# A change to a kernel

A Trainium2 kernel in raw Bass. Each change is traced through the code before it is run; then its result is given, and at the end why.

## The inputs

From the reference program:

~~~python
D_MODEL = 1024
BATCH = 1
SEQ = 256
DEPTH = 2
GRID_W = 64
CTX_LEN = 256
A_WIDTH = D_MODEL // 4
A_GROUPS = 4
A_GDIM = A_WIDTH // A_GROUPS
CHUNK = 128
B_HEAD_DIM = 64
B_HEADS = (D_MODEL // 2) // B_HEAD_DIM
B_KV_HEADS = B_HEADS // 4
B_WIDTH = B_HEADS * B_HEAD_DIM
WINDOW = 128
BLOCK = 128
C_V_DIM = 64
C_QK_DIM = C_V_DIM // 2
C_HEADS = (D_MODEL // 4) // C_V_DIM
C_WIDTH = C_HEADS * C_V_DIM
Q_BLOCK = 128
MIX_WIDTH = A_WIDTH + B_WIDTH + C_WIDTH
PROJ_SIZES = (2 * A_WIDTH, B_WIDTH, B_KV_HEADS * B_HEAD_DIM, B_KV_HEADS * B_HEAD_DIM,
              C_HEADS * 2 * C_QK_DIM, C_HEADS * 2 * C_QK_DIM, C_WIDTH)
PROJ_WIDTH = sum(PROJ_SIZES)
D_FF = 256 * ((8 * D_MODEL // 3 + 255) // 256)
CONV_W = 3
ROPE_BASE = 10000.0
EPS = 1e-6
CHUNK_2 = 64
LEFT_CHUNKS = 8
BAND_CHUNKS = LEFT_CHUNKS + 1
N_HEADS = 16
HEAD_DIM = D_MODEL // N_HEADS
REL_CLIP = 128
LRU_WIDTH = ((4 * D_MODEL // 3 + 127) // 128) * 128
N_LRU_BLOCKS = 16
LRU_C = 8.0
CONV_WIDTH = 4
def setup_inputs(seed=0):
    out = dict(first_inputs(seed))
    for name, value in second_inputs(seed + 1).items():
        if name != "x":
            out[name + "_2"] = value
    return out
def setup_inputs(seed=0):
    import zlib
    import numpy as np
    out = dict(_drawn_inputs(seed))
    spreads = {}
    factors = {'b_ada': 3.143,
     'norm1_g': 8.0,
     'norm2_g': 8.0,
     'a_bs': 8.0,
     'b_qnorm': 8.0,
     'b_knorm': 8.0,
     'b_sink': 8.0,
     'c_qnorm': 8.0,
     'c_knorm': 8.0,
     'c_lam': 8.0,
     'c_subln': 8.0,
     'conv_b': 8.0,
     'lru_gate_a_b_2': 45.411,
     'lru_gate_x_b_2': 8.0,
     'kv_norm_g_2': 6.483,
     'kv_ada_b_2': 8.0,
     'k_norm_g_2': 8.0,
     'q_norm_g_2': 8.0,
     'rel_bias_2': 3.048,
     'lru_conv_b_2': 4.896}
    for name, (base, spread) in spreads.items():
        noise = np.random.default_rng([zlib.crc32(name.encode()), seed]).standard_normal(out[name].shape)
        drawn = base * np.exp(spread * noise) if base else spread * noise
        out[name] = __import__('jax').numpy.asarray(drawn.astype(out[name].dtype))
    for name, factor in factors.items():
        out[name] = (out[name] * factor).astype(out[name].dtype)
    return out
~~~

## The kernel

This version passes the check below. Parts that the changes do not touch are left out, as marked.

~~~python
from contextlib import ExitStack
import math
import numpy as np
import concourse.bass as bass
from concourse import mybir
F32 = mybir.dt.float32
F32R = mybir.dt.float32r
BF16 = mybir.dt.bfloat16
ALU = mybir.AluOpType
ACT = mybir.ActivationFunctionType
AX = mybir.AxisListType.X
P = 128
D = 1024
# ... lines 14 to 23 left out
EPS = 1e-6
NEG = -1e30
# ... lines 26 to 50 left out
CONST = {"ident": 0, "ones": 128, "mask": 256, "cb": 512, "sb": 640, "cc": 768, "sc": 832}
NCONST = 896
# ... lines 53 to 64 left out
MODTYPE = ["shift", "scale", "gate", "shift", "scale", "gate"]
def vec_base(stage):
    return {"L0": 0, "L1": 6, "M0": 12, "KV": 18, "M1": 20}[stage]
def make_units():
# ... lines 69 to 73 left out
        st = f"L{l}"
        full, own = (4, 4) if l == 0 else (4, 2)
        for n, (name, nt) in enumerate([("cq", own), ("ck", full), ("av", own), ("au", own), ("bq0", own),
                                        ("bkv", full), ("bq1", own), ("cv", full)]):
# ... lines 78 to 102 left out
    for n in range(4):
        add("q", "M1", n, KD, 256, 256, nt=2)
    for n in range(4):
        add("out", "M1", n, KD, 256, 256)
    mlp("M1")
# ... lines 108 to 111 left out
WARM_TURN = {("L1", "cq"): 3, ("L1", "bq0"): 3, ("M1", "q"): 4}
UNITS = make_units()
# ... lines 114 to 122 left out
def make_program():
    prog = [("norm", 0, "L0", 512)]
    n = 1
    for st in ("L0", "L1", "M0", "KV", "M1"):
        for u in UNITS:
# ... lines 128 to 130 left out
            if st in ("L0", "L1"):
                if key == ("out", 0):
                    prog.append(("attn", st))
# ... lines 134 to 148 left out
            if st == "M1":
                if key == ("q", 0):
                    prog.append(("norm", 7, "M1", 256))
                if key == ("out", 0):
                    prog.append(("attn", "M1"))
                if key == ("w1", 0):
                    prog.append(("norm", 8, "M1", 256))
# ... lines 156 to 158 left out
FEEDS = {("out", "L0"): 1, ("down", "L0"): 2, ("out", "L1"): 3, ("down", "L1"): 4, ("lend", "M0"): 5,
         ("w2", "M0"): 6, ("out", "M1"): 8}
# ... lines 161 to 170 left out
def ada_plan():
# ... lines 172 to 178 left out
    out, at = [], 8
# ... lines 180 to 185 left out
    for st in ("L0", "L1", "M1"):
# ... lines 187 to 207 left out
def attention_steps(st):
    out = []
    if st == "M1":
        for t in range(2):
            for hg in range(2):
                for q in range(2):
                    h0 = hg * 8 + q * 4
                    out.append(dict(kind="m", t=t, grp=("m", t, hg), last=q == 1, slots=[q * 4 + n for n in range(4)],
# ... lines 216 to 219 left out
    for kind in "cb":
        for t in range(4 if st == "L0" else 2):
            kts = [0, 1, 2, 3] if t < 2 else [2, 3]
            for q in range(4):
                x = dict(kind=kind, t=t, grp=(kind, t), last=q == 3, k0=128 * kts[0], nk=128 * len(kts))
# ... lines 225 to 232 left out
class Counts:
    def __init__(self, known, sems):
        self.known, self.sems, self.seen, self.n = known, sems, {}, {}
    def tick(self, name, key, by=1):
        self.n[name] = self.n.get(name, 0) + by
        assert (name, key) not in self.seen, (name, key)
        self.seen[name, key] = self.n[name]
        self.last = self.sems[name], self.n[name]
        return self.sems[name], by
    def link(self, name):
        self.n[name] = self.n.get(name, 0) + 1
        self.last = self.sems[name], self.n[name]
        return self.sems[name], 1
    def has(self, name, key):
        return (name, key) in self.known
    def at(self, name, key):
        if not self.known:
            return self.sems[name], 1
        return self.sems[name], self.known[name, key]
# ... lines 252 to 255 left out
SEMAPHORES = ["small", "x_in", "hi", "lo", "low", "silu_dve", "raw_used", "raw_split", "unit", "pm_act", "pm_dve", "aux", "aux_act", "aux_dve",
              "silu_c", "mod", "sq", "sqadd", "sqadd_dve", "sumsq", "sd", "rinv", "rspread", "xr", "hhi", "hlo", "xres",
              "zsq", "zss", "zsd", "z", "ztr", "vcopy", "gel", "avn", "mixm", "othi", "otlo",
              "negm", "rec", "p", "pt_act", "pt_dve", "ptr", "pv", "snk", "snkx", "o", "ocs", "ocr", "ocss", "ocsd", "ocn",
              "cv1", "cvd", "silu", "prod", "ghi", "glo", "lg", "lx", "lxd", "lr", "la", "lm", "ls", "lh", "ly", "zn", "adap", "score", "sadd", "cstdma", "rowsdma", "mixdma", "biasdma", "cmb",
              "act_chain", "dve_chain", "pool_chain", "outd", "prep", "prepa"]
def build(nc, A, known):
    with ExitStack() as stack:
        sems = {n: stack.enter_context(nc.semaphore("s_" + n)) for n in SEMAPHORES}
        raw_in = [stack.enter_context(nc.semaphore(f"s_raw{n}")) for n in range(RAW)]
        C = Counts(known, sems)
        tick, at = C.tick, C.at
# ... lines 268 to 303 left out
        cst = sb("cst", NCONST)
        mod = sb("mod", NVEC * 16)
# ... lines 306 to 309 left out
        zst = sb("zst", 2 * 3 * 32)
        eps = sb("eps", 2)
# ... lines 312 to 321 left out
        ident = cst[:, 0:128]
        ones = cst[:, 128:256]
# ... lines 324 to 343 left out
        def aux(key, a=0, n=512):
            b = C.noted("bank", key)
# ... lines 346 to 357 left out
        def finish_at(st, n):
            return n - last_c(st) - LO if st != "M1" else -1
# ... lines 360 to 401 left out
        def moving(u):
            if u["st"] == "M1" and u["kind"] in ("w1", "w2"):
# ... lines 404 to 410 left out
        def wide(u):
            return u["st"] == "M1" and (u["kind"] == "w2" or u["kind"] == "w1" and u["i"] >= LAST_ADA + 2)
# ... lines 413 to 416 left out
        def ptiles(st):
            pts = [zu[:, n * 1024:n * 1024 + 1024] for n in range(2)] if st != "M1" else [zu2[:, :], T[:, 1024:2048]]
# ... lines 419 to 429 left out
        NTOK = {"L0": 4, "L1": 2, "M1": 2}
        groups = {}
        for s in ("L0", "L1", "M1"):
# ... lines 433 to 436 left out
        def _(sp):
            sp.dma_start(feat[:, :], A["feat"]).then_inc(*tick("small", "feat", 16))
            sp.dma_start(cst[:, :], A["cst"]).then_inc(*tick("cstdma", 0, 16))
# ... lines 440 to 456 left out
            for c in range(KD):
                sp.wait_ge(*at("xres", ("M1", "last", c)))
# ... lines 459 to 466 left out
        def rotate(pool, u):
            def link(ins):
                ins.then_inc(*C.link("pool_chain"))
                pool.wait_ge(*C.last)
# ... lines 471 to 485 left out
            for t in range(2):
                zz = view(z[:, t * 256:t * 256 + w], "p (g a h f) -> p g a h f", a=2, h=2, f=f)
                ss = view(sw[:, t * w:(t + 1) * w], "p (g a h f) -> p g a h f", a=2, h=2, f=f)
                sn = view(cst[:, stb + t * d:stb + (t + 1) * d], "p (a h f) -> p a h f", a=2, h=2)
                for h in range(2):
                    pool.tensor_tensor(ss[:, :, :, h, :], zz[:, :, :, 1 - h, :],
                                      sn[:, :, h, :].unsqueeze(1).to_broadcast([P, g, 2, f]), ALU.mult)\
                        .then_inc(*C.link("pool_chain"))
            pool.wait_ge(*C.last)
            for t in range(2):
                zg = view(z[:, t * 256:t * 256 + w], "p (g d) -> p g d", d=d)
                ins = pool.tensor_tensor(zg, zg, cst[:, ct + t * d:ct + (t + 1) * d].unsqueeze(1).to_broadcast([P, g, d]), ALU.mult)
                ins.then_inc(*C.link("pool_chain"))
            pool.wait_ge(*C.last)
            zx = view(z[:, 0:512], "p (t c) -> p t c", t=2)[:, :, 0:w]
            pool.tensor_tensor(zx, zx, view(sw, "p (t c) -> p t c", t=2), ALU.add).then_inc(*tick("z", i))
        @block.gpsimd
        def _(pool):
            pool.dma_start(rows[:, :], bass.AP.partition_broadcast(A["rows"], P)).then_inc(*tick("rowsdma", 0, 16))
            def load_mix(l):
                pool.dma_start(wsT[:, :], A["wsT"][l]).then_inc(*tick("mixdma", ("wsT", l), 16))
                for hh in range(2):
                    src = A["abs"][l, hh]
                    pool.dma_start(bsb[64 * hh:64 * hh + 64, :], bass.AP.partition_broadcast(src, 64))\
                        .then_inc(*tick("mixdma", ("bs", l, hh), 16))
            def add_squares(u):
                n, W = fed_norm(u), 512 if u["T"] == 512 or fed_norm(u) == 2 else 256
                for k in chunks_of(u):
                    if 0 < k < added(n):
                        if k > 1:
                            pool.wait_ge(*at("sqadd", (n, k - 1)))
                        pool.wait_ge(*at("sq", (n, k)))
                        pool.tensor_tensor(sqslot(n, 0, W), sqslot(n, 0, W), sqslot(n, k, W), ALU.add).then_inc(*tick("sqadd", (n, k)))
            load_mix(0)
            for step in PROGRAM:
                if step[0] == "norm":
                    _, n, st, W = step
                    if step[1] == 2:
                        pool.wait_ge(*at("unit", first_of("cq", "L1") - 1))
                        load_mix(1)
                    if n == 6:
# ... lines 527 to 532 stand in the diff
                    if i and fed_norm(UNITS[i - 1]) is not None:
                        add_squares(UNITS[i - 1])
                    if i + 2 in POOL_SPLIT:
                        w = i + 2
                        size = usize(UNITS[w])
                        pool.wait_ge(*at("hi", w))
                        pool.tensor_tensor(wslot(wlo, w, size), slot_raw(RAW_AT["w", w], size), wslot(whi, w, size).bitcast(F32),
                                           ALU.subtract).then_inc(*tick("raw_split", w))
                    if u["kind"] == "up" and u["idx"] % HALF > 0:
                        pool_prod(pool, UNITS[i - 1])
                    if u["kind"] == "down" and u["idx"] % KD == 0:
                        pool_prod(pool, UNITS[i - 1])
                    if is_qk(u):
                        rotate(pool, u)
        @block.scalar
        def _(act):
            def link(ins):
                ins.then_inc(*C.link("act_chain"))
                act.wait_ge(*C.last)
            def split_hi(i):
                if i >= NU:
                    return
                u = UNITS[i]
                raw_ready(act, ("w", i))
                if i >= SPLIT:
                    act.wait_ge(*at("unit", i - SPLIT))
                act.activation(wslot(whi, i, usize(u)), slot_raw(RAW_AT["w", i], usize(u)), ACT.Copy)\
                    .then_inc(*tick("hi", i))
            def squares(n, chunks, W):
                for k in chunks:
                    if n:
                        act.wait_ge(*at("xres", (n, k)))
                    else:
                        act.wait_ge(*at("x_in", 0))
# ... lines 567 to 574 left out
            act.activation(lk[:, 2 * NL:3 * NL], lk[:, NL:2 * NL], ACT.Exp, scale=-1.0).then_inc(*tick("prepa", "lru"))
            act.wait_ge(*at("prep", "eps"))
            act.activation(eps[:, 1:2], eps[:, 0:1], ACT.Sqrt)
# ... lines 578 to 591 left out
            def evac(u):
                i, W, kind = u["i"], u["T"], u["kind"]
                act.wait_ge(*C.last)
                if is_qk(u):
# ... lines 596 to 609 left out
                    act.activation(zst[:, 32:32 + n], zst[:, 0:n], ACT.Sqrt, scale=1.0 / d, bias=eps[:, 0:1]).then_inc(*tick("zsd", i))
# ... lines 611 to 620 left out
                elif kind == "av":
# ... lines 622 to 629 left out
                    act.activation(zst[:, 32:32 + 4 * nt], zst[:, 0:4 * nt], ACT.Sqrt, scale=1.0 / 64, bias=eps[:, 0:1])\
# ... lines 631 to 635 left out
                elif kind == "up":
                    l, j = int(u["st"][1]), u["idx"]
                    act.wait_ge(*at("unit", i))
                    for part in range(2):
# ... lines 640 to 643 left out
                        act.activation(dst, pm(i, part * 512, W), ACT.Identity, scale=fcol("cw", (l * 3 + 1) * 44 + n),
                                       bias=fcol("cb", l * 44 + n)).then_inc(*tick("cv1", (i, part)))
                elif kind == "lin":
# ... lines 647 to 652 left out
                    act.activation(XR[:, j * 256:j * 256 + 256], pm(i, 512, 256), ACT.Identity, scale=fcol("lcw", 3 * NL + j),
                                   bias=fcol("lcb", j)).then_inc(*tick("lx", j))
                elif kind == "lgate":
# ... lines 656 to 663 left out
                    for c, j in enumerate(js):
                        act.activation(rs[:, c * 256:c * 256 + 256], pm(i, c * 512, 256), ACT.Tanh, scale=0.5, bias=lcol(8, j))\
                            .then_inc(*C.link("act_chain"))
                    for c, j in enumerate(js):
                        ins = act.activation(LU[:, j * 256:j * 256 + 256], pm(i, c * 512 + 256, 256), ACT.Tanh, scale=0.5, bias=lcol(9, j))
# ... lines 669 to 671 left out
                    for c, j in enumerate(js):
                        ins = act.activation(LA[:, j * 256:j * 256 + 256], rs[:, c * 256:c * 256 + 256], ACT.Exp, scale=lcol(7, j), bias=lcol(7, j))
                    ins.then_inc(*C.link("act_chain"))
                    act.wait_ge(*C.last)
                    for c, j in enumerate(js):
                        ins = act.activation(rs[:, c * 256:c * 256 + 256], rs[:, c * 256:c * 256 + 256], ACT.Tanh, scale=lcol(6, j), bias=lcol(6, j))
                    ins.then_inc(*tick("lr", u["idx"]))
                elif kind == "w1":
                    act.wait_ge(*at("unit", i))
                    r, g = tslot(2 * (i % 2)), tslot(2 * (i % 2) + 1)
                    if u["idx"] % 8 >= 2:
                        act.wait_ge(*at("glo", i - 2))
                    if wide(u):
                        act.activation(view(r, "p (c t) -> p c t", c=2), view(pm(i, 0, 1024), "p (c t) -> p c t", c=2)[:, :, 256:512],
                                       ACT.Copy).then_inc(*tick("low", i))
                        act.wait_ge(*at("silu_dve", i))
                        k = u["idx"] % 8
                        act.activation(ff_part(k, 0), view(g, "p (c t) -> p c t", c=2), ACT.Copy).then_inc(*tick("ghi", i))
                        return
                    act.activation(view(r, "p (c t) -> p c t", c=2), view(pm(i, 0, 1024), "p (c t) -> p c t", c=2)[:, :, 0:256],
                                   ACT.Relu).then_inc(*tick("pm_act", i))
                    act.wait_ge(*at("pm_act", i))
                    act.activation(g, r, ACT.Square).then_inc(*tick("silu", i))
                    act.wait_ge(*at("silu", i))
                    k = u["idx"] % 8
                    if u["st"] == "M1":
                        act.activation(ff_part(k, 0), view(g, "p (c t) -> p c t", c=2), ACT.Copy).then_inc(*tick("ghi", i))
                    else:
                        act.activation(Ghi[:, k * 512:k * 512 + 512], g, ACT.Copy).then_inc(*tick("ghi", i))
                n = fed_norm(u)
                if n is not None:
                    if chunks_of(u)[-1] == KD - 1:
                        act.wait_ge(*at("prep", "eps"))
                        act.activation(eps[:, 1:2], eps[:, 0:1], ACT.Sqrt)
                    squares(n, chunks_of(u), 512 if u["st"] == "L0" or n == 2 else 256)
            def attn(st):
# ... lines 708 to 717 stand in the diff
                        key = ("OC", st, tp)
                        act.wait_ge(*at("aux", key))
                        dst = view(Hhi[:, 6 * W:8 * W], "p (c t) -> p c t", c=2)[:, :, tp * 256:tp * 256 + 256]
                        act.activation(dst, view(aux(key), "p (c t) -> p c t", c=2), ACT.Copy).then_inc(*tick("othi", key))
                for n in range(len(steps) + LO):
                    if st != "M1" and n == MIX_SPLIT:
                        act.wait_ge(*at("mixm", (st, 1, nt // 2 - 1)))
                        act.wait_ge(*at("unit", first_of("out", st) - 1))
                        act.activation(Hhi[:, 0:256 * nt], ub[:, 0:256 * nt], ACT.Copy).then_inc(*tick("othi", (st, "a")))
                    m = n - LP
                    if 0 <= m < len(steps) and steps[m]["last"] and steps[m]["kind"] != "c":
                        grp = steps[m]["grp"]
                        g = groups[st, grp]
                        before = [q for q, v in groups.items() if v == g - 2 and q[0] == st]
                        if before and before[0][1][0] != "c":
                            act.wait_ge(*at("otlo", before[0]))
                        act.wait_ge(*at("aux", ("R", st, grp)))
                        act.activation(tslot(g % 2), aux(("R", st, grp)), ACT.Copy).then_inc(*tick("aux_act", ("R", st, grp)))
                    m = n - LT
                    if 0 <= m < len(steps) and t_copier(steps[m], 0) == "aux_act":
                        x = steps[m]
                        key = ("T", st, m, 0)
                        act.wait_ge(*at("aux", key))
                        if m >= 2:
                            act.wait_ge(*at("pv", (st, m - 2)))
                        act.activation(PTs[m % 2][:, 0:t_width(x)], aux(key, 0, t_width(x)), ACT.Copy).then_inc(*tick("aux_act", key))
                    if n < len(steps):
                        x = steps[n]
                        g, nk = groups[st, x["grp"]], x["nk"]
                        act.wait_ge(*at("negm", (st, n)))
                        if n >= 2:
                            act.wait_ge(*at("aux", ("T", st, n - 2, t_banks(steps[n - 2]) - 1)))
                        for e, h in enumerate(x["heads"]):
                            if x["kind"] == "m":
                                dst = src = Ps[n % 2][:, e * nk:e * nk + nk]
                                col = x["slots"][e]
                            else:
                                dst, src = Ps[n % 2][:, e * 512:e * 512 + nk], score(n, h["at"], nk)
                                col = x["slots"][e] if x["kind"] == "b" else 2 * x["slots"][0] + e
                            ins = act.activation(dst, src, ACT.Exp, bias=stat(NEGM, g, col, 1), scale=-1.0 if x["kind"] == "m" else 1.0,
                                                 accum_out=stat(DEN, g, col, 1))
                        ins.then_inc(*tick("p", (st, n)))
                        if x["last"] and x["kind"] == "b":
                            act.wait_ge(*at("snk", (st, n)))
                            act.activation(stat(SNK, g), stat(SNK, g), ACT.Exp).then_inc(*tick("snkx", (st, n)))
                    m = n - LO
                    if m >= 0 and steps[m]["last"] and steps[m]["kind"] != "c":
                        x = steps[m]
                        act.wait_ge(*at("pm_dve", ("PO", st, x["grp"])))
                        c0 = 2 if st != "M1" else 4 * x["grp"][2]
                        W = 128 * nt
# ... lines 769 to 776 stand in the diff
                act.wait_ge(*at("sumsq", (n, 7)))
                if not by_token(n):
                    act.activation(rinv_of(n, W), PO[:, 0:W], ACT.Sqrt, scale=1.0 / D, bias=eps[:, 0:1]).then_inc(*tick("sd", n))
                    return
                act.activation(rcol[:, 0:W // 128], view(PO[:, 0:W // 64], "p (t z) -> p t z", z=2)[:, :, 0], ACT.Sqrt,
                               scale=1.0 / D, bias=eps[:, 0:1]).then_inc(*tick("sd", n))
            root(0, 512)
            split_hi(0)
            act.wait_ge(*at("prep", "lam"))
            act.activation(view(lamt[:, :], "p (l c) -> p l c", l=2)[:, :, 2:4], view(lamt[:, :], "p (l c) -> p l c", l=2)[:, :, 0:2],
                           ACT.Exp).then_inc(*tick("prepa", "lam"))
            for step in PROGRAM:
                if step[0] == "norm":
                    _, n, st, W = step
                    if n not in (0, 7):
                        root(n, W)
                    v = vec_base(st) + (3 if n in (1, 3, 5, 8) else 0)
                    for s, (k, whos) in enumerate(norm_pieces(n, W)):
                        act.wait_ge(*at("xr", (n, s)))
                        if n == 0 and s == 0:
                            act.wait_ge(*at("aux_dve", ("ada", ("first", 0))))
                        for who in whos:
                            o = k * W + who * 256 if n != 8 else k * 512
                            ins = act.activation(Hhi[:, o:o + 256], hslot(s)[:, who * 256:who * 256 + 256], ACT.Identity,
                                                 bias=modc(v, who, k))
                        ins.then_inc(*tick("hhi", (n, s)))
                        if n == 0 and s == 11:
                            split_hi(1)
                elif step[0] == "attn":
                    prev = UNITS[first_of("out", step[1]) - 1]
                    attn(step[1])
                elif step[0] == "lsplit":
                    for j in range(3, NL):
                        split_x(j)
                elif step[0] == "lscan":
                    def lroot(p):
# ... lines 813 to 815 left out
                        act.activation(XR[:, q], XR[:, q], ACT.Sqrt, scale=-0.25).then_inc(*tick("ls", p))
# ... lines 817 to 830 left out
                else:
                    u = UNITS[step[1]]
# ... lines 833 to 856 left out
        def _(dve):
            def link(ins):
                ins.then_inc(*C.link("dve_chain"))
                dve.wait_ge(*C.last)
# ... lines 861 to 871 left out
            def ada(a):
# ... lines 873 to 880 left out
                if two or part == 0:
                    dve.wait_ge(*C.last)
                for k in range(4):
                    w = slot_raw(n, UMAX)[:, k * 512:k * 512 + 512]
                    kk = part * 4 + k
                    for who in range(2 if two else 1):
# ... lines 887 to 896 left out
                        else:
                            ins.then_inc(*C.link("dve_chain"))
                        marks[half] = C.last
# ... lines 900 to 902 left out
            def ada_first_done(hv):
# ... lines 904 to 910 left out
                if mod_of(v) == "scale":
# ... lines 912 to 915 left out
            def ada_done(v):
# ... lines 917 to 932 left out
                if mod_of(v) == "scale":
# ... lines 934 to 937 left out
                    dve.scalar_tensor_tensor(out=both, in0=both, scalar=1.0, in1=g, op0=ALU.add, op1=ALU.mult).then_inc(*tick("mod", v))
            def mod_ready(v):
                return at("aux_dve", ("ada", v if 2 * v >= DIRECT else ("first", 2 * v + 1)))
            dve.memset(eps[:, :], EPS).then_inc(*tick("prep", "eps"))
# ... lines 942 to 948 left out
            link(dve.reciprocal(res, w2))
# ... lines 950 to 983 left out
            dve.tensor_copy(maskb[:, 64:192].bitcast(BF16), cst[:, CONST["mask"]:CONST["mask"] + 256]).then_inc(*tick("prep", "mask"))
            def head_norm(u):
# ... lines 986 to 990 left out
                dve.reduce_sum(zst[:, 0:n], view(T[:, 0:nt * w], "p (g d) -> p g d", d=d), AX).then_inc(*tick("zss", i))
                dve.wait_ge(*at("zsd", i))
                link(dve.reciprocal(zst[:, 64:64 + n], zst[:, 32:32 + n]))
# ... lines 994 to 999 left out
                r4 = view(zst[:, 64:64 + n], "p (t g) -> p t g", t=nt).unsqueeze(3).to_broadcast([P, nt, g, d])
# ... lines 1001 to 1011 left out
            def residual(u):
# ... lines 1013 to 1016 left out
                final = u["kind"] == "w2" and st == "M1" and u["idx"] >= KD
# ... lines 1018 to 1020 left out
                for m, c in enumerate(cs):
# ... lines 1022 to 1024 left out
                    for who in range(W // 256):
# ... lines 1026 to 1032 left out
                        elif lastw and final:
                            ins.then_inc(*tick("xres", (st, "last", c)))
# ... lines 1035 to 1037 left out
            def evac(u):
                i, W, kind = u["i"], u["T"], u["kind"]
                dve.wait_ge(*C.last)
                if is_qk(u):
                    head_norm(u)
                elif kind == "av":
                    nt = u["nt"]
                    dve.wait_ge(*at("zsq", i))
                    dve.reduce_sum(zst[:, 0:4 * nt], view(T[:, 0:nt * 256], "p (g d) -> p g d", d=64), AX).then_inc(*tick("zss", i))
                    dve.wait_ge(*at("zsd", i))
                    link(dve.reciprocal(zst[:, 64:64 + 4 * nt], zst[:, 32:32 + 4 * nt]))
                    v4 = view(view(vt[:, :], "p (t c) -> p t c", t=4)[:, 0:nt, 0:256], "p t (g d) -> p t g d", d=64)
                    r4 = view(zst[:, 64:64 + 4 * nt], "p (t g) -> p t g", t=nt).unsqueeze(3).to_broadcast([P, nt, 4, 64])
# ... lines 1051 to 1090 left out
                elif kind == "w1":
# ... lines 1092 to 1101 left out
                    if u["st"] == "M1":
# ... lines 1103 to 1117 left out
            def mix(st, j):
                nt = NTOK[st]
                W = 128 * nt
                dve.wait_ge(*at("mixdma", ("bs", int(st[1]), 1)))
                dve.wait_ge(*at("pm_act", first_of("au", st)))
                for tp in range(nt // 2):
                    key = ("mix", st, j, tp)
                    dve.wait_ge(*C.last)
                    dve.wait_ge(*at("aux", key))
                    o = 1024 + (j * 2 + tp) % 2 * 256
                    m = T[:, o:o + 256]
                    for hh in range(2):
                        q = slice(64 * hh, 64 * hh + 64)
                        src = PX[q, C.noted("bank", key), :].rearrange("p (t g c) -> p t g c", t=2, g=2)[:, :, hh, :]
                        bs = bsb[q, j * 128:j * 128 + 128].unsqueeze(1).to_broadcast([64, 2, 128])
                        mm = m[q, :].rearrange("p (t c) -> p t c", t=2)
                        dve.tensor_tensor(mm, src, bs, ALU.add).then_inc(*(tick("aux_dve", key) if hh else C.link("dve_chain")))
                    dve.wait_ge(*C.last)
                    gate = ub[:, j * W + tp * 256:j * W + tp * 256 + 256]
                    dve.tensor_tensor(gate, m, gate, ALU.mult).then_inc(*tick("mixm", (st, j, tp)))
            def attn(st):
                steps = attention_steps(st)
                Ps, PTs = ptiles(st)
                nt = NTOK[st]
                W = 128 * nt
                def finish_c(stage):
                    l = int(st[1])
                    oc = T[:, 1024:1024 + 256 * nt]
                    oh = view(oc, "p (g d) -> p g d", d=64)
                    if stage == 0:
                        dve.wait_ge(*at("pm_dve", ("PO", st, ("c", nt - 1))))
                        dve.tensor_tensor(sqo[:, 0:256 * nt], oc, oc, ALU.mult).then_inc(*tick("ocs", st))
                    elif stage == 1:
                        dve.wait_ge(*at("ocs", st))
# ... lines 1152 to 1158 stand in the diff
                        dve.wait_ge(*at("ocr", st))
                        dve.tensor_tensor(oh, oh, row("sub", l).unsqueeze(1).to_broadcast([P, 4 * nt, 64]), ALU.mult).then_inc(*tick("ocn", st))
                def finish_low():
                    for tp in range(nt // 2):
                        key = ("OC", st, tp)
                        dve.wait_ge(*at("othi", key))
                        dst, hi = (view(b[:, 6 * W:8 * W], "p (c t) -> p c t", c=2)[:, :, tp * 256:tp * 256 + 256] for b in (Hlo, Hhi))
                        dve.tensor_tensor(dst, view(aux(key), "p (c t) -> p c t", c=2), hi.bitcast(F32), ALU.subtract)\
                            .then_inc(*tick("aux_dve", key))
                dve.wait_ge(*C.last)
                if st == "M1":
                    dve.wait_ge(*at("biasdma", 0))
                    link(dve.memset(view(bias2[0:64, :], "p (h k) -> p h k", h=16)[:, :, 192:256], NEG))
                for n in range(len(steps) + LO):
                    if finish_at(st, n) == 6:
                        finish_low()
                    if n < len(steps):
                        x = steps[n]
                        g, nk, k = groups[st, x["grp"]], x["nk"], x["kind"]
                        dve.wait_ge(*at("score", (st, n)))
                        if k == "m":
                            if n >= 2:
                                dve.wait_ge(*at("aux", ("T", st, n - 2, t_banks(steps[n - 2]) - 1)))
                            for e, h in enumerate(x["heads"]):
                                b0 = (x["h0"] + e) * 256 + 256 - nk
                                ins = dve.tensor_tensor_reduce(out=Ps[n % 2][:, e * nk:e * nk + nk], in0=score(n, h["at"], nk), in1=bias2[:, b0:b0 + nk],
                                                               scale=-1.0, scalar=-NEG, op0=ALU.add, op1=ALU.min,
                                                               accum_out=stat(NEGM, g, x["slots"][e], 1))
                            ins.then_inc(*tick("negm", (st, n)))
                        else:
                            two = PM[:, n % 2, :].rearrange("p (e k) -> p e k", e=2)[:, :, 0:nk]
                            if k == "b":
                                s = x["slots"][0]
                                link(dve.tensor_reduce(stat(REC, g, s, 2), two, AX, ALU.max, negate=True))
# ... lines 1193 to 1195 left out
                                if x["last"]:
# ... lines 1197 to 1202 left out
                    if 0 <= m < len(steps) and steps[m]["kind"] == "c":
# ... lines 1204 to 1207 left out
                        link(dve.reciprocal(stat(REC, g, 2 * s, 2), stat(DEN, g, 2 * s, 2)))
# ... lines 1209 to 1214 left out
                    if 0 <= m < len(steps) and steps[m]["last"] and steps[m]["kind"] != "c":
# ... lines 1216 to 1221 left out
                        dve.reciprocal(stat(REC, g), stat(DEN, g)).then_inc(*tick("rec", ("R", st, x["grp"])))
# ... lines 1223 to 1233 left out
                    if 0 <= m < len(steps) and steps[m]["last"]:
# ... lines 1235 to 1248 left out
                    if m >= 0 and steps[m]["last"] and steps[m]["kind"] != "c":
# ... lines 1250 to 1252 left out
                        c0 = 2 if st != "M1" else 4 * x["grp"][2]
# ... lines 1254 to 1257 left out
                    if finish_at(st, n) in (0, 1, 3, 4):
                        finish_c(finish_at(st, n))
                    if st != "M1" and n == MIX_SPLIT:
# ... lines 1261 to 1289 left out
            dve.reciprocal(rinv_of(0, 512)[:, 0:256], rinv_of(0, 512)[:, 0:256]).then_inc(*tick("rinv", (0, 0)))
            split_lo(0)
            for step in PROGRAM:
                if step[0] == "norm":
                    _, n, st, W = step
# ... lines 1295 to 1299 left out
                    for s in range(len(pieces) + 1):
                        if s < len(pieces):
                            k, whos = pieces[s]
                            part = whos if len(pieces) > KD else [0]
                            if by_token(n):
                                if s == 0 and n != 7:
                                    dve.reciprocal(rcol[:, 4:4 + W // 128], rcol[:, 0:W // 128]).then_inc(*tick("rinv", n))
                                if s == 0:
                                    dve.wait_ge(*at("rspread", n if n != 7 else 6))
                            elif k == 0 and (n or part[0]):
                                q = slice(part[0] * 256, part[0] * 256 + 256) if len(pieces) > KD else slice(0, W)
                                dve.reciprocal(r[:, q], r[:, q]).then_inc(*tick("rinv", (n, part[0])))
# ... lines 1312 to 1350 left out
                elif step[0] == "attn":
                    last = UNITS[first_of("out", step[1]) - 1]
                    if is_qk(last):
                        qk_copy(last)
                    attn(step[1])
                elif step[0] == "lsplit":
                    for j in range(3, NL):
                        split_x(j)
                elif step[0] == "lscan":
# ... lines 1360 to 1395 left out
                else:
                    u = UNITS[step[1]]
# ... lines 1398 to 1418 left out
        def _(pe):
            items = []
            sums = []
            def take(key):
                n = len(items)
                if n >= AUXN:
                    old = items[n - AUXN]
                    for name in ("aux_act", "aux_dve"):
                        if C.has(name, old):
                            pe.wait_ge(*at(name, old))
                items.append(key)
                C.note("bank", key, n % AUXN)
                return PX[:, n % AUXN, :]
            def warm(key, count):
                if count:
                    dst = take(("warm",) + key)
                for _ in range(count):
                    pe.matmul(dst[:, 0:256], ones, cst[:, 0:256], start=True, stop=True)
            def split_done(i):
                return at("raw_split", i) if i in POOL_SPLIT else at("raw_used", RAW_AT["w", i])
            def pm_free(i):
                if i >= 2 and UNITS[i]["kind"] != "lend" and not (UNITS[i]["kind"] == "lpart" and UNITS[i]["idx"]):
                    u = UNITS[i - 2]
                    for name in ("pm_act", "pm_dve"):
                        if C.has(name, i - 2):
# ... lines 1444 to 1450 left out
                    if u["kind"] in ("out", "down", "lend", "w2"):
# ... lines 1452 to 1455 left out
                        elif u["st"] == "M1" and u["kind"] == "w2" and u["idx"] >= KD:
                            pe.wait_ge(*at("xres", ("M1", "last", c)))
            def three(out, st_hi, st_lo, mv_hi, mv_lo, first, last):
                pe.matmul(out, st_hi, mv_hi, start=first, stop=False)
                pe.matmul(out, st_hi, mv_lo, start=False, stop=False)
                return pe.matmul(out, st_lo, mv_hi, start=False, stop=last)
            def operand_ready(u, k):
# ... lines 1463 to 1468 left out
                elif kind == "out" and idx == 0:
                    if st == "M1":
# ... lines 1471 to 1474 left out
                    elif k < 6:
                        for t in range(NTOK[st]):
                            pe.wait_ge(*at("otlo", (st, ("b", t))))
                    else:
                        for tp in range(NTOK[st] // 2):
                            pe.wait_ge(*at("aux_dve", ("OC", st, tp)))
            def norm_before(u):
# ... lines 1482 to 1486 left out
                if kind in ("cq", "lin", "k", "q"):
                    return {"L0": 0, "L1": 2, "M0": 4, "KV": 6, "M1": 7}[st]
# ... lines 1489 to 1497 left out
                tiled = "nt" in u
# ... lines 1499 to 1622 left out
            def transposes(u):
                i, nt = u["i"], u["nt"]
                z = zbuf(u)
                if u["st"] != "M1" or u["idx"] == 3:
# ... lines 1627 to 1634 left out
            def ada_rows(v):
# ... lines 1636 to 1639 left out
                for part in range(1 if v < CTXV else 2):
                    for r in range(4):
                        a, w = (r * 512, 512) if v < CTXV else (r // 2 * 1024 + part * 512 + r % 2 * 256, 256)
                        ins = pe.matmul(dst[32 * r:32 * r + 32, 0:w], ones[:, 0:32], acc[:, a:a + w], start=(part == 0),
# ... lines 1644 to 1652 left out
            def sumsq(n, k, W):
                first = k == 0
                if first:
                    if n in (1, 3, 8):
                        st = {1: "L0", 3: "L1", 8: "M1"}[n]
                        g = attention_steps(st)[-1]["grp"]
                        pe.wait_ge(*at("pm_dve", ("PO", st, g)))
                    elif n:
                        pe.wait_ge(*(at("xr", last_piece(n - 1)) if by_token(n - 1) else at("sd", n - 1)))
                pe.wait_ge(*(at("sqadd" if n else "sqadd_dve", (n, added(n) - 1)) if first else at("sq", (n, k))))
                if not by_token(n):
                    pe.matmul(PO[:, 0:W], ones, sqslot(n, k, W), start=first, stop=(k == 7)).then_inc(*tick("sumsq", (n, k)))
                    return
                nt = W // 128
                for t in range(nt):
                    ins = pe.matmul(PO[:, 2 * t:2 * t + 2], sqslot(n, k, W)[:, t * 128:t * 128 + 128], ones[:, 0:2],
                                    start=(first and t == 0), stop=(k == 7 and t == nt - 1))
                ins.then_inc(*tick("sumsq", (n, k)))
            def spread(n, W):
                pe.wait_ge(*at("rinv", n))
                for t in range(W // 128):
                    ins = pe.matmul(PO[:, t * 128:t * 128 + 128], rcol[:, 4 + t:5 + t].to_broadcast([P, 128]), ident,
                                    start=(t == 0), stop=(t == W // 128 - 1))
                ins.then_inc(*tick("rspread", n))
            def mix(st, j):
                pe.wait_ge(*at("mixdma", ("bs", int(st[1]), 1)))
                pe.wait_ge(*at("avn", first_of("av", st)))
                for tp in range(NTOK[st] // 2):
                    key = ("mix", st, j, tp)
                    dst = take(key)
                    for t in range(2):
                        tt = tp * 2 + t
                        ins = pe.matmul(dst[:, t * 256:t * 256 + 256], vt[:, tt * 640 + j * 128:tt * 640 + j * 128 + 128],
# ... lines 1686 to 1692 stand in the diff
                nt = NTOK[st]
                if st != "M1":
                    pe.wait_ge(*at("pm_act", first_of("cv", st)))
                    pe.wait_ge(*at("pm_act", first_of("au", st)))
                    pe.wait_ge(*at("vcopy", first_of("bkv", st)))
                    pe.wait_ge(*at("aux_dve", ("qkT", first_of("ck", st), 1)))
                    pe.wait_ge(*at("pm_dve", first_of("bkv", st)))
                else:
                    pe.wait_ge(*at("aux_dve", ("qkT", first_of("q", st) + 3, 1)))
                    pe.wait_ge(*at("pm_act", first_of("v", "KV") + 3))
                    pe.wait_ge(*at("pm_dve", first_of("q", st) + 3))
                pe.wait_ge(*at("prep", "mask"))
                for n in range(len(steps) + LO):
                    if n < len(steps):
                        x = steps[n]
                        nk, t = x["nk"], x["t"]
                        if x["kind"] == "b":
                            pe.wait_ge(*at("aux_dve", ("qkT", first_of("bq1", st), 1)))
                        if n == 2:
                            warm(("attn", st), 4 if st != "M1" else 2)
                        if n >= 2:
                            if st == "M1":
                                pe.wait_ge(*at("negm", (st, n - 2)))
                            else:
                                pe.wait_ge(*at("p", (st, n - 2)))
                        q, kk, w = (QT, QT, 512) if st != "M1" else (QT2, KT2, 256)
                        mask = x["kind"] == "b" and t < 2
                        for h in x["heads"]:
                            b, K = h["base"], h["K"]
                            ins = pe.matmul(score(n, h["at"], nk), q[b:b + K, h["qc"] * w + t * 128:h["qc"] * w + t * 128 + 128],
                                            kk[b:b + K, h["kc"] * w + x["k0"]:h["kc"] * w + x["k0"] + nk], start=True, stop=not mask)
                        if mask:
                            for h in x["heads"]:
# ... lines 1726 to 1729 left out
                    if 0 <= m < len(steps) and steps[m]["last"] and steps[m]["kind"] != "c":
# ... lines 1731 to 1759 left out
                    if 0 <= m < len(steps):
                        x = steps[m]
                        if x["slots"][0] == 0:
                            if m == 0:
                                pe.wait_ge(*(at("sd", 0) if st == "L0" else at("xr", last_piece({"L1": 2, "M1": 7}[st]))))
# ... lines 1765 to 1773 left out
                        else:
                            each = 512 if x["kind"] == "b" else x["nk"]
                            for pair in range(0, len(x["slots"]), 2):
                                col = x["slots"][pair] * 64
                                for c in range(len(x["v"][0])):
                                    for e in range(2):
                                        kt, off = x["v"][pair + e][c]
                                        v = vt[:, kt * 640 + off:kt * 640 + off + 64] if st != "M1" else VT2[:, kt * 1024 + off:kt * 1024 + off + 64]
# ... lines 1782 to 1785 left out
                    if finish_at(st, n) == 5:
# ... lines 1787 to 1795 left out
            def direct_part(hv, part):
# ... lines 1797 to 1801 left out
                for g in range(4):
                    kk = part * 4 + g
                    ins = pe.matmul(PX[32 * g:32 * g + 32, C.noted("bank", key), :], silr[:, kk * 32:kk * 32 + 32],
# ... lines 1805 to 1826 left out
            for step in PROGRAM:
                if step[0] in ("norm", "attn"):
                    if step[0] == "norm" and late:
                        sumsq(*late.pop(0))
                        warm(("sum", step[1]), WARM_SUM.get(step[1], 0))
# ... lines 1832 to 1834 left out
                    if step[0] == "norm":
                        warm(("norm", step[1]), WARM_NORM.get(step[1], 0))
                if step[0] == "norm" and by_token(step[1]) and step[1] != 7:
                    spread(step[1], step[3])
                    warm(("spread", step[1]), WARM_SPREAD[step[1]])
                if step[0] == "attn":
                    last = UNITS[first_of("out", step[1]) - 1]
                    if is_qk(last):
                        transposes(last)
                    attn(step[1])
                if step[0] == "unit":
                    u = UNITS[step[1]]
# ... lines 1847 to 1868 left out
        return C.seen
# ... lines 1870 to 1878 left out
def _lay_out(I):
# ... lines 1880 to 1951 left out
    bias = f["rel_bias_2"][0][:, np.clip(q - k, -128, 128) + 128].transpose(1, 0, 2)
    out = {n: np.stack(v) for n, v in store.items()}
    out.update(ada=np.stack(ada), feat=feat, rows=rows, x0=x0, wsT=wsT, abs=abs_, bias=bias, cst=_constants())
# ... lines 1955 to 1990 left out
~~~

## The check

Each version is built for the chip and then run in the instruction-level simulator with its race detector on. The run must end, and the outputs must be finite and agree with the reference within bounds. A version can fail by a data race, a semaphore race, a deadlock, NaN or inf, wrong values, a read of memory that it has not written, or a refusal by the build. The simulator fills memory that was never written with NaN and refuses most reads of bytes that still belong to an earlier tile.

## Change 1, to the kernel above

~~~diff
--- before.py
+++ after.py
@@ -527,6 +527,12 @@
                         pool.wait_ge(*at("unit", first_of("k", "KV") - 1))
                         src = A["bias"]
                         pool.dma_start(view(bias2[:, :], "p (h k) -> p h k", h=16), src).then_inc(*tick("biasdma", 0, 16))
+                if step[0] == "attn" and step[1] != "M1":
+                    n = 4 * NTOK[step[1]]
+                    pool.wait_ge(*at("ocss", step[1]))
+                    pool.tensor_scalar(zst[:, 32:32 + n], zst[:, 0:n], 1.0 / 64, EPS, ALU.mult, ALU.add).then_inc(*C.link("pool_chain"))
+                    pool.wait_ge(*C.last)
+                    pool.tensor_scalar(zst[:, 64:64 + n], zst[:, 32:32 + n], -0.5, None, ALU.pow).then_inc(*tick("ocsd", step[1]))
                 if step[0] == "unit":
                     u = UNITS[step[1]]
                     i = u["i"]
@@ -708,10 +714,6 @@
                 steps = attention_steps(st)
                 Ps, PTs = ptiles(st)
                 nt = NTOK[st]
-                def finish_root():
-                    act.wait_ge(*at("ocss", st))
-                    act.activation(zst[:, 32:32 + 4 * nt], zst[:, 0:4 * nt], ACT.Sqrt, scale=1.0 / 64, bias=eps[:, 0:1])\
-                        .then_inc(*tick("ocsd", st))
                 def finish_copy():
                     W = 128 * nt
                     for tp in range(nt // 2):
@@ -769,8 +771,6 @@
                         dst = view(Hhi[:, c0 * W:(c0 + 4) * W], "p (c t) -> p c t", c=4)[:, :, x["t"] * 128:x["t"] * 128 + 128]
                         act.activation(dst, view(tslot(groups[st, x["grp"]] % 2), "p (c t) -> p c t", c=4), ACT.Copy)\
                             .then_inc(*tick("othi", (st, x["grp"])))
-                    if finish_at(st, n) == 2:
-                        finish_root()
                     if finish_at(st, n) == 5:
                         finish_copy()
             def root(n, W):
@@ -1152,7 +1152,6 @@
                         dve.reduce_sum(zst[:, 0:4 * nt], view(sqo[:, 0:256 * nt], "p (g d) -> p g d", d=64), AX).then_inc(*tick("ocss", st))
                     elif stage == 3:
                         dve.wait_ge(*at("ocsd", st))
-                        link(dve.reciprocal(zst[:, 64:64 + 4 * nt], zst[:, 32:32 + 4 * nt]))
                         dve.tensor_tensor(oh, oh, zst[:, 64:64 + 4 * nt].unsqueeze(2).to_broadcast([P, 4 * nt, 64]), ALU.mult)\
                             .then_inc(*tick("ocr", st))
                     elif stage == 4:
@@ -1686,7 +1685,7 @@
                                         wsT[:, j * 256:j * 256 + 256], start=True, stop=True)
                     ins.then_inc(*tick("aux", key))
             def keep_busy(dst):
-                pe.matmul(dst[:, 0:256], ones, cst[:, 0:256], start=True, stop=True)
+                pe.matmul(dst[:, 0:128], ones, cst[:, 0:128], start=True, stop=True)
             def attn(st):
                 steps = attention_steps(st)
                 Ps, PTs = ptiles(st)
~~~

### Trace

1. The diff, hunk by hunk.
 - Pool program loop: at ("attn","L0") and ("attn","L1") it adds a wait on "ocss", a `tensor_scalar` from `zst[:, 0:n]` to `zst[:, 32:32+n]` (pool_chain), a wait, and a `pow` from there into `zst[:, 64:64+n]`, ticking "ocsd".
 - ACT `attn`: `finish_root` (wait "ocss", Sqrt into `zst[:, 32:...]`, tick "ocsd") is removed.
 - ACT loop: the call at `finish_at(st, n) == 2` is removed.
 - DVE stage 3: the linked reciprocal from column 32 to column 64 is removed.
 - PE `keep_busy`: the write and the moving operand shrink from 256 to 128 columns.

2. Shapes and values. `NTOK` is 4 for L0 and 2 for L1, so n = 16 and then 8. The ranges are 0:16, 32:48, 64:80, then 0:8, 32:40, 64:72. `zst` has 2 * 3 * 32 = 192 columns, so all are in bounds and the three ranges do not overlap. The old result was 1 / sqrt(x/64 + EPS). The new one is (x * 1/64 + EPS) ^ -0.5, the same function. The base is a mean of squares plus 1e-6, hence positive, so `pow` yields no NaN. The second call passes scalar2 = None with one op, a single-op form. Both operands are SBUF, which GpSimd may touch; no PSUM is involved. The Trainium skill does not say which ALU ops Pool supports, so `pow` there stays a small risk.

3. Does Pool read bytes already written? DVE stage 1 writes `zst[:, 0:4 * nt]` with `.then_inc(*tick("ocss", st))`, and Pool waits for that value. The second Pool instruction reads the first one's output. The Trainium skill's GPSIMD page warns that consecutive Pool instructions are no barrier across cores; here the partitions match and `pool.wait_ge(*C.last)` follows the `pool_chain` link, so the read is ordered in any case.

4. Does the Pool write meet an older access of columns 32:48 or 64:80? Before attention, ACT wrote 32: in the `is_qk` and "av" evacuations and ticked "zsd". DVE waited on "zsd" and linked its reciprocal, then read 64: in the normalising multiply. DVE `attn` begins with `dve.wait_ge(*C.last)`, which waits for the latest DVE tick before attention. DVE is a strict FIFO, and ocss is incremented by a later instruction. Pool's wait on ocss therefore comes after the DVE reads, and through "zsd" after the ACT writes.

5. Do later accesses follow the Pool ones? Stage 3 keeps `dve.wait_ge(*at("ocsd", st))`, and ocsd is incremented by the pow that writes the 64: columns. The multiply then reads `zst[:, 64:64 + 4 * nt]` directly. The next DVE write of 0:n or 64: comes later on DVE, after that wait, and the pow follows Pool's waited read of 0:n. A later ACT write of 32: waits for a "zss" tick that DVE issues after it. The pow read of 32: is complete when ocsd rises, so this order holds too.

6. What did the removed reciprocal link carry? It waited for DVE work before the multiply. The multiply updates `oh` in place; `oc` was written before the "pm_dve" PO tick that stage 0 waits on, and its reader in stage 0 ticks "ocs", which stage 1 waits on. The multiply needs nothing else from the link, and stage 4 waits on "ocr" as before.

7. What did ACT's removed wait on "ocss" protect? Later ACT instructions in the loop bring their own waits: "aux" for the R and T copies, "pv" for PT slots, "negm" for the exponentials, "pm_dve" for PO. `finish_copy` waits on "aux" of ("OC", st, tp), the PE product of `oc`; the PE lines that issue it are left out. `tslot(g % 2)` is written only after the R key. No printed ACT access used zst or sqo in this span on the strength of that wait alone.

8. Semaphores. "ocsd" receives 1 for L0 and 2 for L1, from Pool only. `tick` asserts unique keys, and no other printed code ticks ocsd. `pool_chain` counts are produced in Pool order; in `rotate` the printed links end in `pool.wait_ge(*C.last)`, and the new link is waited at once. `C.last` after the new block is the ocsd tick, a Pool increment. The local `n` is reassigned by each norm step and is otherwise unused across steps.

9. Can Pool, parked on ocss, block attention? Pool reaches ("attn", L) after all units before ("out", 0). The rotations of cq, ck, bq0, bkv and bq1 precede it, since cv is the last unit in the list. Splits issued are those with w = i + 2, so up to out 1. The next Pool item is at out 0: `pool_prod` does not apply, `add_squares` of cv is not in FEEDS, and a possible split of w = out 2 needs `hi` for w.

10. Would that split have been needed inside attention, for instance to free a raw slot for `ada` weights? ACT primes split_hi(0) and split_hi(1) around norm 0, so a unit step i presumably calls i + 2; those lines are left out. On that reading `hi` for out 2 is issued after ACT's `attn`, so Pool never ran ahead there. DVE reaches stage 1 from stage 0, PO and pm_dve, with no new Pool tick in between. Stage 3 then needs ocsd, and Pool needs only ocss, so no cycle appears in the printed lines.

11. `keep_busy`: `ones` and `cst[:, 0:128]` are each 128 columns, loaded by the cst DMA. The output is 128 fp32 columns, 512 bytes, inside one bank and a subset of the former range. Its callers are left out, but a filler with `start=True` writing fewer columns adds no access. It clears the same bank × quadrant bits as before; the columns 128:256 it formerly overwrote would matter only to a reader of filler data, which no printed line shows.

12. Weighing. No fault follows from the printed lines. The riskiest new access is Pool's write of `zst[:, 64:64+n]`, closed by the ocss wait before it and the ocsd wait before the multiply. The remaining doubts are builder support for `pow` on Pool and the left-out callers. The forecast is a pass.

Verdict before the run: it passes the check (chance of passing: 85 in 100).

### Result

The version was refused by the build.

~~~text
AssertionError: tensor_scalar on nc.gpsimd: op0=pow and op1=bypass must each be one of bypass, add, subtract, mult, max, min, is_equal, is_gt, is_ge, is_le, is_lt, the Pool engine's TENSOR_SCALAR op set (neuron-cc: NCC_IXCG966 "Instruction engine check failed (Pool)"; a bit-vector op pair is a Vector-engine-only form there, NCC_IBIR766). not_equal and the bit-vector ops run on nc.vector.tensor_scalar; divide, pow, mod and abs_max on neither engine's tensor_scalar
  line 1986, in kernel: counts = write_program(nc, arrays, place, counts)
  line 1978, in write_program: return build(nc, A, known)
  line 502, in build: @block.gpsimd
  line 535, in _: pool.tensor_scalar(zst[:, 64:64 + n], zst[:, 32:32 + n], -0.5, None, ALU.pow).then_inc(*tick("ocsd", step[1]))
~~~

## Why change 1 failed

Another version passed the same check. Against the failing version:

~~~diff
--- before.py
+++ after.py
@@ -527,12 +527,6 @@
                         pool.wait_ge(*at("unit", first_of("k", "KV") - 1))
                         src = A["bias"]
                         pool.dma_start(view(bias2[:, :], "p (h k) -> p h k", h=16), src).then_inc(*tick("biasdma", 0, 16))
-                if step[0] == "attn" and step[1] != "M1":
-                    n = 4 * NTOK[step[1]]
-                    pool.wait_ge(*at("ocss", step[1]))
-                    pool.tensor_scalar(zst[:, 32:32 + n], zst[:, 0:n], 1.0 / 64, EPS, ALU.mult, ALU.add).then_inc(*C.link("pool_chain"))
-                    pool.wait_ge(*C.last)
-                    pool.tensor_scalar(zst[:, 64:64 + n], zst[:, 32:32 + n], -0.5, None, ALU.pow).then_inc(*tick("ocsd", step[1]))
                 if step[0] == "unit":
                     u = UNITS[step[1]]
                     i = u["i"]
@@ -714,6 +708,10 @@
                 steps = attention_steps(st)
                 Ps, PTs = ptiles(st)
                 nt = NTOK[st]
+                def finish_root():
+                    act.wait_ge(*at("ocss", st))
+                    act.activation(zst[:, 32:32 + 4 * nt], zst[:, 0:4 * nt], ACT.Sqrt, scale=1.0 / 64, bias=eps[:, 0:1])\
+                        .then_inc(*tick("ocsd", st))
                 def finish_copy():
                     W = 128 * nt
                     for tp in range(nt // 2):
@@ -771,6 +769,8 @@
                         dst = view(Hhi[:, c0 * W:(c0 + 4) * W], "p (c t) -> p c t", c=4)[:, :, x["t"] * 128:x["t"] * 128 + 128]
                         act.activation(dst, view(tslot(groups[st, x["grp"]] % 2), "p (c t) -> p c t", c=4), ACT.Copy)\
                             .then_inc(*tick("othi", (st, x["grp"])))
+                    if finish_at(st, n) == 2:
+                        finish_root()
                     if finish_at(st, n) == 5:
                         finish_copy()
             def root(n, W):
@@ -1152,6 +1152,7 @@
                         dve.reduce_sum(zst[:, 0:4 * nt], view(sqo[:, 0:256 * nt], "p (g d) -> p g d", d=64), AX).then_inc(*tick("ocss", st))
                     elif stage == 3:
                         dve.wait_ge(*at("ocsd", st))
+                        link(dve.reciprocal(zst[:, 64:64 + 4 * nt], zst[:, 32:32 + 4 * nt]))
                         dve.tensor_tensor(oh, oh, zst[:, 64:64 + 4 * nt].unsqueeze(2).to_broadcast([P, 4 * nt, 64]), ALU.mult)\
                             .then_inc(*tick("ocr", st))
                     elif stage == 4:
~~~

The message names the added line `pool.tensor_scalar(zst[:, 64:64 + n], zst[:, 32:32 + n], -0.5, None, ALU.pow)`. The build checks each op of a `tensor_scalar` on `nc.gpsimd` against a fixed set: bypass, add, subtract, mult, max, min and five comparisons, namely is_equal, is_gt, is_ge, is_le and is_lt. `op0=pow` is not in it; the `None` second scalar gives `op1=bypass`, which is.

The rule comes from the message alone.

The instruction is emitted when the Pool block meets its first attention step, `("attn", "L0")`, where n = 16. The `tensor_scalar` printed just before it uses `ALU.mult, ALU.add`, both in the set, so the build got past it and stopped at the pow. The build stops there, so no wait or data order of this version was ever tried.

In the passing version the first hunk of the repair removes both Pool instructions. The other three put the old route back: the ACT `Sqrt` of `finish_root`, which ticks "ocsd", its call at `finish_at(st, n) == 2`, and the linked `dve.reciprocal` from columns 32 to 64. That cures the fault, since no pow remains in the added or restored code. Applying the first hunk alone would leave stage 3 without a producer for "ocsd" and for the inverse roots in columns 64 on.

On a chip. The build refuses this version, so no program exists and nothing reaches a chip.

The trace in hindsight. Step 2 went wrong. It said "The Trainium skill does not say which ALU ops Pool supports, so `pow` there stays a small risk", and step 12 carried this on as a remaining doubt beside a forecast of a pass. The legality of `pow` on Pool was left open and then weighed as though likely.

The printed code gave a warning, though not the rule. The Pool compute instructions printed in the passing kernel are `tensor_tensor` with `ALU.mult`, `ALU.add` and `ALU.subtract`; none uses `tensor_scalar` or `ALU.pow`. The kernel obtains each printed inverse root of this kind from an ACT `ACT.Sqrt` and a `dve.reciprocal`. The new line therefore rested on nothing printed, and a reader who knows Pool's op set would have refused it at sight.

Step 12 also chose the wrong riskiest access: it named the write of `zst[:, 64:64+n]` for its ordering, where the instruction itself was illegal. The printed lines agree with the ordering traced in steps 4 and 5 as far as they go; the ACT wait on "zss" that step 5 names is in lines left out, and the ordering is not run in the failing version.

To carry over. When a change moves arithmetic to `nc.gpsimd` `tensor_scalar`, check each ALU op against the set the build accepts for that engine before tracing waits; `pow` is not in it.
